# Rework of the expert loop's last unit and of the final normalisation: norm-weight broadcast through TensorE into PSUM, split last w3 load, reassigned banks for the last combine, halved output stores

A Trainium2 kernel in raw Bass, reviewed for correctness before it was run.

## The reference

~~~python
import math
import jax
import jax.numpy as jnp
from jax import lax
import numpy as np
D_MODEL = 1024
BATCH = 1
SEQ = 512
DEPTH = 1
FOX_HEADS = 4
FOX_HEAD_DIM = D_MODEL // 16
RET_HEADS = 4
RET_HEAD_DIM = D_MODEL // 16
GDN_HEADS = 4
GDN_HEAD_DIM = D_MODEL // 8
FOX_WIDTH = FOX_HEADS * FOX_HEAD_DIM
RET_WIDTH = RET_HEADS * RET_HEAD_DIM
GDN_WIDTH = GDN_HEADS * GDN_HEAD_DIM
D_MIX = FOX_WIDTH + RET_WIDTH + GDN_WIDTH
Q_BLOCK = 128
RET_CHUNK = 128
GDN_CHUNK = 64
CONV_WIDTH = 4
RET_ANGLE_BASE = 10000.0
N_GROUPS = 4
EXPERTS_PER_GROUP = 8
TOP_K_EXPERTS = 2
EXPERT_FF = D_MODEL // 4
NORM_EPS = 1e-6
IN_SPLITS = (FOX_WIDTH, FOX_WIDTH, FOX_WIDTH, FOX_HEADS,
             RET_WIDTH, RET_WIDTH, RET_WIDTH, RET_WIDTH,
             GDN_WIDTH, GDN_WIDTH, GDN_WIDTH, GDN_WIDTH, GDN_HEADS, GDN_HEADS)
D_IN = sum(IN_SPLITS)
kernel_name = "hybrid_fox_retnet_gdn_hmoe"
F32 = jnp.float32
def rms_norm(x, w):
    xf = x.astype(F32)
    y = xf * lax.rsqrt(jnp.mean(xf * xf, axis=-1, keepdims=True) + NORM_EPS)
    return (y * w.astype(F32)).astype(x.dtype)
def head_rms(t):
    return t * lax.rsqrt(jnp.mean(t * t, axis=-1, keepdims=True) + NORM_EPS)
def l2_normalize(t):
    return t * lax.rsqrt(jnp.sum(t * t, axis=-1, keepdims=True) + NORM_EPS)
def split_columns(y):
    cuts = np.cumsum(IN_SPLITS)[:-1].tolist()
    return jnp.split(y, cuts, axis=-1)
def to_heads(t, n_heads):
    b, s, _ = t.shape
    return t.reshape(b, s, n_heads, -1).transpose(0, 2, 1, 3)
def merge_heads(t):
    b, h, s, d = t.shape
    return t.transpose(0, 2, 1, 3).reshape(b, s, h * d)
def rotary(t, pos):
    d = t.shape[-1]
    inv = 1.0 / (RET_ANGLE_BASE ** jnp.linspace(0.0, 1.0, d // 2, dtype=F32))
    ang = pos[:, None] * inv[None, :]
    cos, sin = jnp.cos(ang), jnp.sin(ang)
    t1, t2 = t[..., : d // 2], t[..., d // 2:]
    return jnp.concatenate([t1 * cos - t2 * sin, t1 * sin + t2 * cos], axis=-1)
def fox_attention(q, k, v, log_f):
    b, h, s, d = q.shape
    scale = d ** -0.5
    c = jnp.cumsum(log_f, axis=-1)
    nb = s // Q_BLOCK
    qb = q.reshape(b, h, nb, Q_BLOCK, d).transpose(2, 0, 1, 3, 4)
    cb = c.reshape(b, h, nb, Q_BLOCK).transpose(2, 0, 1, 3)
    kpos = jnp.arange(s)
    def one_block(args):
        q_blk, c_blk, i = args
        logits = jnp.einsum("bhqd,bhkd->bhqk", q_blk, k) * scale + c_blk[..., None] - c[..., None, :]
        qpos = i * Q_BLOCK + jnp.arange(Q_BLOCK)
        logits = jnp.where(kpos[None, :] <= qpos[:, None], logits, -jnp.inf)
        p = jax.nn.softmax(logits, axis=-1)
        return jnp.einsum("bhqk,bhkd->bhqd", p, v)
    o = lax.map(one_block, (qb, cb, jnp.arange(nb)))
    return o.transpose(1, 2, 0, 3, 4).reshape(b, h, s, d)
def retention(q, k, v):
    b, h, s, dk = q.shape
    dv = v.shape[-1]
    C = RET_CHUNK
    n = s // C
    log_g = jnp.log1p(-jnp.exp2(-5.0 - jnp.arange(h, dtype=F32)))
    idx = jnp.arange(C, dtype=F32)
    rel = idx[:, None] - idx[None, :]
    dmat = jnp.where(rel[None] >= 0, jnp.exp(jnp.maximum(rel, 0.0)[None] * log_g[:, None, None]), 0.0)
    qc = q.reshape(b, h, n, C, dk)
    kc = k.reshape(b, h, n, C, dk)
    vc = v.reshape(b, h, n, C, dv)
    scores = jnp.einsum("bhnid,bhnjd->bhnij", qc, kc) * dmat[None, :, None]
    o_intra = jnp.einsum("bhnij,bhnjv->bhniv", scores, vc)
    k_w = kc * jnp.exp((C - 1 - idx)[None, :] * log_g[:, None])[None, :, None, :, None]
    chunk_kv = jnp.einsum("bhncd,bhncv->nbhdv", k_w, vc)
    chunk_decay = jnp.exp(C * log_g)[None, :, None, None]
    def step(state, kv):
        return state * chunk_decay + kv, state
    _, s_prev = lax.scan(step, jnp.zeros((b, h, dk, dv), F32), chunk_kv)
    q_w = qc * jnp.exp((idx + 1.0)[None, :] * log_g[:, None])[None, :, None, :, None]
    o_inter = jnp.einsum("bhncd,nbhdv->bhncv", q_w, s_prev)
    return (o_intra + o_inter).reshape(b, h, s, dv)
def causal_depthwise_conv(x, w):
    kw, ch = w.shape
    return lax.conv_general_dilated(
        x, w[:, None, :].astype(x.dtype), window_strides=(1,), padding=[(kw - 1, 0)],
        dimension_numbers=("NWC", "WIO", "NWC"), feature_group_count=ch)
def gated_delta_rule(q, k, v, g, beta):
    b, h, s, dk = q.shape
    dv = v.shape[-1]
    C = GDN_CHUNK
    n = s // C
    qc = (q * dk ** -0.5).reshape(b, h, n, C, dk)
    kc = k.reshape(b, h, n, C, dk)
    vc = v.reshape(b, h, n, C, dv)
    gc = jnp.cumsum(g.reshape(b, h, n, C), axis=-1)
    bc = beta.reshape(b, h, n, C, 1)
    idx = jnp.arange(C)
    incl = idx[:, None] >= idx[None, :]
    strict = idx[:, None] > idx[None, :]
    diff = gc[..., :, None] - gc[..., None, :]
    decay = jnp.where(incl, jnp.exp(jnp.where(incl, diff, 0.0)), 0.0)
    kb = kc * bc
    lower = jnp.where(strict, jnp.einsum("bhnid,bhnjd->bhnij", kb, kc) * decay, 0.0)
    a_mat = lower + jnp.eye(C, dtype=F32)
    rhs = jnp.concatenate([vc * bc, kb * jnp.exp(gc)[..., None]], axis=-1)
    sol = lax.linalg.triangular_solve(a_mat, rhs, left_side=True, lower=True, unit_diagonal=True)
    u0, w = sol[..., :dv], sol[..., dv:]
    attn = jnp.where(incl, jnp.einsum("bhnid,bhnjd->bhnij", qc, kc) * decay, 0.0)
    g_last = gc[..., -1]
    q_g = qc * jnp.exp(gc)[..., None]
    k_tail = kc * jnp.exp(g_last[..., None] - gc)[..., None]
    xs = (jnp.moveaxis(u0, 2, 0), jnp.moveaxis(w, 2, 0), jnp.moveaxis(attn, 2, 0),
          jnp.moveaxis(q_g, 2, 0), jnp.moveaxis(k_tail, 2, 0), jnp.moveaxis(g_last, 2, 0))
    def step(state, inp):
        u0_i, w_i, attn_i, q_i, k_i, gl_i = inp
        u = u0_i - jnp.einsum("bhcd,bhdv->bhcv", w_i, state)
        o = jnp.einsum("bhcd,bhdv->bhcv", q_i, state) + jnp.einsum("bhij,bhjv->bhiv", attn_i, u)
        state = state * jnp.exp(gl_i)[..., None, None] + jnp.einsum("bhcd,bhcv->bhdv", k_i, u)
        return state, o
    _, o = lax.scan(step, jnp.zeros((b, h, dk, dv), F32), xs)
    return jnp.moveaxis(o, 0, 2).reshape(b, h, s, dv)
def hybrid_mixer(h, w_in, fox_forget_bias, gdn_conv_w, gdn_a_log, gdn_dt_bias, gdn_norm_w, w_out):
    b, s, _ = h.shape
    y = jnp.einsum("bsd,dn->bsn", h, w_in)
    fq, fk, fv, ff, rq, rk, rv, rg, gq, gk, gv, gz, ga, gb = split_columns(y)
    log_f = jax.nn.log_sigmoid(ff.astype(F32) + fox_forget_bias.astype(F32)).transpose(0, 2, 1)
    o_fox = fox_attention(to_heads(fq, FOX_HEADS).astype(F32), to_heads(fk, FOX_HEADS).astype(F32),
                          to_heads(fv, FOX_HEADS).astype(F32), log_f)
    o_fox = merge_heads(o_fox)
    pos = jnp.arange(s, dtype=F32)
    rq_h = rotary(to_heads(rq, RET_HEADS).astype(F32), pos)
    rk_h = rotary(to_heads(rk, RET_HEADS).astype(F32), pos) * RET_HEAD_DIM ** -0.5
    o_ret = retention(rq_h, rk_h, to_heads(rv, RET_HEADS).astype(F32))
    o_ret = merge_heads(head_rms(o_ret)) * jax.nn.silu(rg.astype(F32))
    qkv = jnp.concatenate([gq, gk, gv], axis=-1).astype(F32)
    qkv = jax.nn.silu(causal_depthwise_conv(qkv, gdn_conv_w.astype(F32)))
    cq, ck, cv = jnp.split(qkv, [GDN_WIDTH, 2 * GDN_WIDTH], axis=-1)
    log_a = -jnp.exp(gdn_a_log.astype(F32)) * jax.nn.softplus(ga.astype(F32) + gdn_dt_bias.astype(F32))
    beta = jax.nn.sigmoid(gb.astype(F32))
    o_gdn = gated_delta_rule(l2_normalize(to_heads(cq, GDN_HEADS)), l2_normalize(to_heads(ck, GDN_HEADS)),
                             to_heads(cv, GDN_HEADS), log_a.transpose(0, 2, 1), beta.transpose(0, 2, 1))
    o_gdn = merge_heads(head_rms(o_gdn) * gdn_norm_w.astype(F32)) * jax.nn.silu(gz.astype(F32))
    mix = jnp.concatenate([o_fox, o_ret, o_gdn], axis=-1).astype(h.dtype)
    return jnp.einsum("bsm,md->bsd", mix, w_out).astype(h.dtype)
def hier_moe(h, rg_w, rg_b, re_w, re_b, w1, w3, w2):
    b, s, d = h.shape
    t = h.reshape(b * s, d)
    n_exp = N_GROUPS * EXPERTS_PER_GROUP
    grp_prob = jax.nn.softmax(jnp.einsum("td,dg->tg", t, rg_w).astype(F32) + rg_b.astype(F32), axis=-1)
    grp_p, grp_idx = lax.top_k(grp_prob, 1)
    exp_logits = jnp.einsum("td,dn->tn", t, re_w).astype(F32).reshape(-1, N_GROUPS, EXPERTS_PER_GROUP)
    exp_logits = exp_logits + re_b.astype(F32)
    sel = jnp.take_along_axis(exp_logits, grp_idx[:, :, None], axis=1)[:, 0]
    exp_p, exp_idx = lax.top_k(jax.nn.softmax(sel, axis=-1), TOP_K_EXPERTS)
    gate_w = grp_p * exp_p / jnp.sum(exp_p, axis=-1, keepdims=True)
    flat = grp_idx * EXPERTS_PER_GROUP + exp_idx
    gates = jnp.einsum("tk,tkn->tn", gate_w, jax.nn.one_hot(flat, n_exp, dtype=F32))
    gates = gates.reshape(-1, N_GROUPS, EXPERTS_PER_GROUP)
    out = jnp.zeros((t.shape[0], d), F32)
    for gi in range(N_GROUPS):
        a = jnp.einsum("td,edf->tef", t, w1[gi]).astype(F32)
        u = jnp.einsum("td,edf->tef", t, w3[gi]).astype(F32)
        hid = jax.nn.silu(a) * u * gates[:, gi, :, None]
        out = out + jnp.einsum("tef,efd->td", hid, w2[gi].astype(F32))
    return out.reshape(b, s, d).astype(h.dtype)
def setup_inputs(seed: int = 0) -> dict:
    key = jax.random.key(seed)
    ks = jax.random.split(key, 20)
    def nrm(k, shape, scale):
        return scale * jax.random.normal(k, shape, F32)
    x = jax.random.normal(ks[0], (BATCH, SEQ, D_MODEL), F32)
    norm1_w = 1.0 + nrm(ks[1], (DEPTH, D_MODEL), 0.02)
    w_in = nrm(ks[2], (DEPTH, D_MODEL, D_IN), D_MODEL ** -0.5)
    fox_forget_bias = jnp.linspace(1.0, 5.0, FOX_HEADS, dtype=F32)[None, :] + nrm(ks[3], (DEPTH, FOX_HEADS), 0.1)
    gdn_conv_w = nrm(ks[4], (DEPTH, CONV_WIDTH, 3 * GDN_WIDTH), CONV_WIDTH ** -0.5)
    gdn_a_log = jnp.log(jax.random.uniform(ks[5], (DEPTH, GDN_HEADS), F32, 1.0, 16.0))
    dt = jnp.exp(jax.random.uniform(ks[6], (DEPTH, GDN_HEADS), F32, math.log(1e-3), math.log(0.1)))
    gdn_dt_bias = dt + jnp.log(-jnp.expm1(-dt))
    gdn_norm_w = 1.0 + nrm(ks[7], (DEPTH, GDN_HEAD_DIM), 0.02)
    w_out = nrm(ks[8], (DEPTH, D_MIX, D_MODEL), D_MIX ** -0.5)
    norm2_w = 1.0 + nrm(ks[9], (DEPTH, D_MODEL), 0.02)
    router_group_w = nrm(ks[10], (DEPTH, D_MODEL, N_GROUPS), D_MODEL ** -0.5)
    router_group_b = nrm(ks[11], (DEPTH, N_GROUPS), 0.01)
    router_expert_w = nrm(ks[12], (DEPTH, D_MODEL, N_GROUPS * EXPERTS_PER_GROUP), D_MODEL ** -0.5)
    router_expert_b = nrm(ks[13], (DEPTH, N_GROUPS, EXPERTS_PER_GROUP), 0.01)
    expert_w1 = nrm(ks[14], (DEPTH, N_GROUPS, EXPERTS_PER_GROUP, D_MODEL, EXPERT_FF), D_MODEL ** -0.5)
    expert_w3 = nrm(ks[15], (DEPTH, N_GROUPS, EXPERTS_PER_GROUP, D_MODEL, EXPERT_FF), D_MODEL ** -0.5)
    expert_w2 = nrm(ks[16], (DEPTH, N_GROUPS, EXPERTS_PER_GROUP, EXPERT_FF, D_MODEL), EXPERT_FF ** -0.5)
    final_norm_w = 1.0 + nrm(ks[17], (D_MODEL,), 0.02)
    return {"x": x, "norm1_w": norm1_w, "w_in": w_in, "fox_forget_bias": fox_forget_bias,
            "gdn_conv_w": gdn_conv_w, "gdn_a_log": gdn_a_log, "gdn_dt_bias": gdn_dt_bias,
            "gdn_norm_w": gdn_norm_w, "w_out": w_out, "norm2_w": norm2_w,
            "router_group_w": router_group_w, "router_group_b": router_group_b,
            "router_expert_w": router_expert_w, "router_expert_b": router_expert_b,
            "expert_w1": expert_w1, "expert_w3": expert_w3, "expert_w2": expert_w2,
            "final_norm_w": final_norm_w}
def reference(x, norm1_w, w_in, fox_forget_bias, gdn_conv_w, gdn_a_log, gdn_dt_bias, gdn_norm_w,
              w_out, norm2_w, router_group_w, router_group_b, router_expert_w, router_expert_b,
              expert_w1, expert_w3, expert_w2, final_norm_w):
    for l in range(DEPTH):
        h = rms_norm(x, norm1_w[l])
        x = x + hybrid_mixer(h, w_in[l], fox_forget_bias[l], gdn_conv_w[l], gdn_a_log[l],
                             gdn_dt_bias[l], gdn_norm_w[l], w_out[l])
        h = rms_norm(x, norm2_w[l])
        x = x + hier_moe(h, router_group_w[l], router_group_b[l], router_expert_w[l], router_expert_b[l],
                         expert_w1[l], expert_w3[l], expert_w2[l])
    return rms_norm(x, final_norm_w)
_drawn_inputs = setup_inputs
def setup_inputs(seed=0):
    import zlib
    import numpy as np
    out = dict(_drawn_inputs(seed))
    spreads = {}
    factors = {'gdn_norm_w': 3.372,
     'router_group_b': 15.118,
     'router_expert_b': 13.492,
     'final_norm_w': 8.255,
     'norm2_w': 3.113}
    for name, (base, spread) in spreads.items():
        noise = np.random.default_rng([zlib.crc32(name.encode()), seed]).standard_normal(out[name].shape)
        drawn = base * np.exp(spread * noise) if base else spread * noise
        out[name] = jnp.asarray(drawn.astype(out[name].dtype))
    for name, factor in factors.items():
        out[name] = (out[name] * factor).astype(out[name].dtype)
    return out
~~~

## The kernel before

This version passed the check below.

Parts that the change does not touch are left out, as marked.

~~~python
from contextlib import ExitStack
import math
import numpy as np
import concourse.bass as bass
from concourse import mybir
F32 = mybir.dt.float32
F32R = mybir.dt.float32r
BF16 = mybir.dt.bfloat16
I32 = mybir.dt.int32
U32 = mybir.dt.uint32
ACT = mybir.ActivationFunctionType
ALU = mybir.AluOpType
AX_X = mybir.AxisListType.X
P = 128
D = 1024
S = 512
T = S // P
KC = D // P
HK = KC // 2
NH = 4
HD = 64
GW = NH * P
EPS = 1e-6
NG = 4
EG = 8
NE = NG * EG
FF = 256
CAP = 64
PAIRS = NE // 2
NEG = -1e30
LEVELS = 6
HB = P // 2
FQ, FK, FV, FFG = 0, 256, 512, 768
RQ, RK, RV, RG = 772, 1028, 1284, 1540
GQ, GK, GV, GZ, GA, GB = 1796, 2308, 2820, 3332, 3844, 3848
WMAX = 260
GROUPS = [("n", "zb", GZ + 260, 260), ("n", "fv", FV, 260),
# ... lines 38 to 41 left out
GIDX = {g[1]: i for i, g in enumerate(GROUPS)}
NIN = len(GROUPS)
GR_IN = 2 * NIN
OUTB = [(0, 512), (512, 256), (768, 256)]
NOUT = len(OUTB)
QUARTERS = [(0, 1), (4, 5), (6, 7), (2, 3)]
GRANULES = [(i // 2, i % 2, 2, tuple(range(i % 2 * HK, i % 2 * HK + HK)), GROUPS[i // 2][2], GROUPS[i // 2][3], GROUPS[i // 2][0])
# ... lines 49 to 51 left out
GR = len(GRANULES)
# ... lines 53 to 56 left out
AFTER = {g: [] for g in range(GR_IN)}
# ... lines 58 to 77 left out
FOX = [(u // T, u % T) for u in range(NH // 2 * T)]
NFOX = len(FOX)
KSTEPS = NFOX + 2
WS = {1: 1, 3: 2, 5: 3}
OO = {0: 0, 2: 1, 4: 2, 6: 3}
RS = {0: (0, 0), 1: (0, 2), 3: (2, 0), 4: (2, 2)}
RO = {2: 0, 5: 1}
RT = {3: 0, 6: 1}
MT = [4, 5, 6, 7, 2, 3]
PW = [S - j * P for j in range(T)]
POFF = [sum(PW[:j]) for j in range(T)]
# ... lines 89 to 142 left out
ORDER_A, ORDER_B = tensor_orders()
BANK = {}
# ... lines 145 to 155 left out
CONST = {}
# ... lines 157 to 162 left out
NCONST = _at
RING = 4096
NSTAY = CONST["tri"][0]
def constant_table():
# ... lines 167 to 198 left out
    put("iota", np.tile(np.arange(CAP).reshape(4, 16).T.ravel(), (P, 1)))
    put("tok1", pos + 1)
    put("thr", np.tile(np.arange(8) * CAP, (P, 1)))
    put("desc", np.tile(NE - np.arange(NE), (P, 1)))
    put("gdesc", np.tile(NG - np.arange(NG), (P, 1)))
# ... lines 204 to 206 left out
def build(nc, consts, x, n1w, w_in, foxb, convw, alog, dtb, gnw, w_out, n2w, rgw, rgb, rew, reb,
          ew1, ew3, ew2, fnw, out):
    KB = 1024
    BASE = RING + 128
# ... lines 211 to 213 left out
    RM = R2 + 29 * KB
# ... lines 215 to 220 left out
    with ExitStack() as ctx:
        def at(name, shape, offset, dt=F32):
            return nc.alloc_sbuf_tensor_at(name, shape, dt, offset=BASE + offset)
        def sem(name):
            return ctx.enter_context(nc.semaphore(name))
        arena = ctx.enter_context(nc.sbuf_tensor("arena", [P, (229344 - BASE) // 4 - 16], F32))
        CT = at("CT", [P, NCONST], C0)
# ... lines 228 to 241 left out
        PDT = at("PDT", [P, 4], q0 + 32)
        PAL = at("PAL", [P, 4], q0 + 64)
        PFB = at("PFB", [P, 4], q0 + 96)
        PRB = at("PRB", [P, NG + NE], q0 + 128)
        PCW = at("PCW", [P, 4, 12], q0 + 288)
        PGN = at("PGN", [P, P], q0 + 480)
# ... lines 248 to 277 left out
        FX = [R9 + (8 + 2 * i) * KB for i in range(6)] + [R1 + (20 + 2 * i) * KB for i in range(6)]
        Sx = [[at(f"Sx{i}{j}", [P, S], FX[j + 2 * i]) for j in range(2)] for i in range(2)]
        Pf = [[at(f"Pf{i}{j}", [P, S], FX[6 + j + 2 * i]) for j in range(2)] for i in range(2)]
        PT = [[at(f"PT{i}{j}", [P, T, P], FX[(4 if i == 0 else 10) + j]) for j in range(2)] for i in range(2)]
# ... lines 282 to 292 left out
        UP, DN = slice(0, HB), slice(HB, P)
# ... lines 294 to 313 left out
        GAB = sml(0, 32).rearrange("p (t n) -> p t n", t=T)
        FFT = sml(32, 16).rearrange("p (t n) -> p t n", t=T)
# ... lines 316 to 324 left out
        pb = [ctx.enter_context(nc.psum_tensor(f"bank{i}", [P, 512], F32)) for i in range(8)]
# ... lines 326 to 345 left out
        mixr_done = sem("mixr_done"); mixg_done = sem("mixg_done"); rk_done = sem("rk_done"); silu2_done = sem("silu2_done"); s_x2 = sem("s_x2in")
        s_out = sem("s_out")
        def psum(name):
            return pb[BANK[name][0]]
        def part(a, g):
            n, w = len(GRANULES[g][3]), GRANULES[g][5]
            if n == HK:
                return a[:, :, 0:w]
            return a.rearrange("p c n -> p (c n)")[:, 0:n * w].rearrange("p (c n) -> p c n", c=n)
        def out_chunks(n):
            c0, w = OUTB[n]
            return range(c0 // P, (c0 + w) // P)
        def vb4(name, r=slice(0, P)):
            return psum(name)[r, 0:NH * HB].rearrange("p (h n) -> p h n", h=NH)
        def wait_full(e, name):
# ... lines 361 to 365 left out
        def release(ins, name):
            return ins.then_inc(free[BANK[name][0]], 1)
        tcol = {"v0": 8, "v1": 10, "k0": 4, "k1": 6, "q0": 0, "q1": 2}
        CONVN = {"v0": 0, "v1": 2, "k0": 4, "k1": 6, "q0": 8, "q1": 10}
        x2 = at("x2", [P, T, D], R3)
        W1_AT = [125 * KB, 93 * KB, 29 * KB, R3]
        W3_AT = [141 * KB, 109 * KB, 45 * KB, 13 * KB]
        W2_AT = [157 * KB, 77 * KB, 61 * KB]
        x2T = at("x2T", [P, KC, S], R3 + 16 * KB)
        sqj = at("sqj", [P, 256], R3 + 32 * KB)
        rtA = at("rtA", [P, 1024], R3 + 32 * KB)
        rtB = at("rtB", [P, 1024], R3 + 36 * KB)
        fnb = at("fnb", [P, D], W3_AT[1])
        rw = at("rw", [P, KC, NG + NE], R3 + 40 * KB)
        n2p = at("n2p", [P, KC], R3 + 40 * KB + KC * (NG + NE) * 4)
        assert R3 + 40 * KB + KC * (NG + NE + 1) * 4 <= 229344 - BASE
        w1 = [at(f"w1_{i}", [P, 2, KC * FF], W1_AT[i]) for i in range(4)]
        w3 = [at(f"w3_{i}", [P, 2, KC * FF], W3_AT[i]) for i in range(4)]
        w2 = [at(f"w2_{i}", [P, 2, 2 * D], W2_AT[i]) for i in range(3)]
        xT = at("xT", [P, KC, P], 173 * KB)
        xg = [at(f"xg{i}", [P, D], R3 + (16 + 4 * i) * KB) for i in range(3)]
        oy0 = C0 + -(-NSTAY * 4 // 32) * 32
        oy = [at(f"oy{i}", [P, D], oy0 + 4 * i * KB) for i in range(2)]
        assert oy0 + 8 * KB <= W3_AT[3] <= C0 + CONST["dm"][0] * 4 + 8 * KB and C0 + CONST["dm"][0] * 4 <= W3_AT[3]
        sa = at("sa", [P, FF], R3 + 28 * KB)
        hid = at("hid", [P, 2, P], R3 + 29 * KB)
        hidT = at("hidT", [P, 2, P], R3 + 30 * KB)
        sel = at("sel", [P, T, 2, CAP], R3 + 36 * KB)
        sel1 = at("sel1", [P, T, 2, CAP], R3 + 29 * KB)
        ix0 = R3 + 41 * KB + 192
        emp = at("emp", [P, 1], ix0)
# ... lines 397 to 400 left out
        TG = at("TG", [P, T, PAIRS, 4], R3 + 38 * KB)
# ... lines 402 to 404 left out
        onesb = at("onesb", [P, P], R3 + 39 * KB + 512, BF16)
        yt = [at(f"yt{i}", [P, 2, D], W1_AT[2] + 8 * KB * i) for i in range(T)]
        jk = at("jk", [P, D], W1_AT[0])
        selT = at("selT", [P, S], W1_AT[0] + 4 * KB)
        zt = at("zt", [P, D], R3 + 32 * KB)
        rv4 = lambda a, n, w: (rtA if n == 0 else rtB)[:, a:a + T * w].rearrange("p (t n) -> p t n", t=T)
        Wt, rank, oh1, oh2, LG = rv4(0, 0, NE), rv4(128, 0, NE), rv4(256, 0, NE), rv4(384, 0, NE), rv4(512, 0, NG + NE)
        r1 = lambda i: rtA[:, 656 + 4 * i:660 + 4 * i]
        gm, gmx, gsum, gp, m1, m2, mm1, e2, den, gate0, gate1, ss2, r2, ssf, rf = (r1(i) for i in range(15))
        ssp = rtA[:, 740:756]
        Mc = rtA[:, 760:760 + (T + 1) * NE]
# ... lines 416 to 421 left out
        cbd = nc.dram_tensor("cbd", [2, NH * T, P], F32, kind="Internal")
        h2d = nc.dram_tensor("h2d", [S, D], F32, kind="Internal")
        yd = nc.dram_tensor("yd", [2 * S, D], F32, kind="Internal")
        w1v = ew1.rearrange("(a q) p n -> q p a n", a=2)
        w3v = ew3.rearrange("(a q) p n -> q p a n", a=2)
        w2v = ew2[0].rearrange("(a g) e (p c) d -> (g e) p a (c d)", a=2, c=2)
        outv = out[0].rearrange("(t p) d -> t p d", p=P)
        s_rw = sem("s_rw"); ss2_done = sem("ss2_done"); s_h2d = sem("s_h2d")
        rf_done = sem("rf_done"); one_set = sem("one_set"); pass_done = sem("pass_done"); rw_ready = sem("rw_ready"); lg_used = sem("lg_used"); ssp_done = sem("ssp_done"); ssp_sum = sem("ssp_sum"); r2_done = sem("r2_done")
        rexp_in = sem("rexp_in"); rexp_done = sem("rexp_done")
        m_done = sem("m_done"); route_done = sem("route_done")
        slots_freed = sem("slots_freed")
        w1_full = [sem(f"w1_full{i}") for i in range(4)]
        w3_full = [sem(f"w3_full{i}") for i in range(4)]
        w2_full = [sem(f"w2_full{i}") for i in range(3)]
        sel_ready = sem("sel_ready"); idx_full = sem("idx_full"); idx_ready = sem("idx_ready"); gathered = [sem(f"gathered{i}") for i in range(3)]
        xt_full = sem("xt_full"); xt_ready = sem("xt_ready"); up_full = sem("up_full"); gate_full = sem("gate_full"); sa_ready = sem("sa_ready"); loop_self = sem("loop_self"); next_rank = sem("next_rank"); pool_step = sem("pool_step")
        hid_ready = sem("hid_ready"); ht_full = sem("ht_full"); ht_ready = sem("ht_ready")
        oyA = sem("oyA"); oyB = sem("oyB"); scattered = [sem(f"scattered{i}") for i in range(2)]; s_fn = sem("s_fn")
        s_y = [sem(f"s_y{t}") for t in range(T)]
        s_zero = sem("s_zero"); zero_set = sem("zero_set"); gw_ready = sem("gw_ready"); tok_ready = sem("tok_ready"); rows_half = sem("rows_half"); w1_half = sem("w1_half")
        selt_full = sem("selt_full"); last_full = sem("last_full"); yy_done = sem("yy_done")
        LAST = [(0, 1), (2, 3), (4, 7), (5, 6)]
        acc_done = sem("acc_done")
        ssf_done = sem("ssf_done"); fin_done = sem("fin_done")
        def third(p, u):
            return p * (6 if u % 3 == 0 else 5) + u // 3
        def passes(e, unit, start, stop=None):
            start(0)
            e.wait_ge(route_done, 1)
            n = e.value_load(npi[0:1, 0:1], min_val=1, max_val=S // CAP)
            with e.Fori(0, n) as p:
                for u in range(PAIRS):
                    unit(p, u)
                if stop is not None:
                    stop(p)
                e.sem_inc(pass_done, 1)
                with e.If(p + 1 < n):
                    start(p + 1)
            return n
        def col(a, q):
            return a[:, bass.ds(q, 1)] if not isinstance(q, int) else a[:, q:q + 1]
        block = ctx.enter_context(nc.Block())
        @block.sync
        def _(sp):
            def tokens(t):
                sp.dma_start(X0[:, t, :], x[0, t * P:(t + 1) * P, :]).then_inc(s_x[t], 16)
            tokens(0)
# ... lines 470 to 502 left out
            def rows_in(t):
                sp.dma_start(gB[t], cbd.ap()[1:2, NH * t:NH * (t + 1), :].rearrange("o (a b) n -> o a b n", a=2).broadcast_to([P, 2, 2, P])
                             ).then_inc(s_gB[t], 16)
            sp.wait_ge(zero_set, 1)
            for g in range(3, GR_IN + 4):
                granule(g)
# ... lines 509 to 518 left out
                if 4 <= g < 12:
                    sp.dma_start(yd.ap().rearrange("(a p) d -> a p d", p=P)[g - 4], zt[:, :]).then_inc(s_zero, 16)
            def residual(t):
                sp.dma_start(x2[:, t, :], x[0, t * P:(t + 1) * P, :]).then_inc(s_x2, 16)
            def load_w1(u):
                sp.dma_start(w1[u % 4][:, :, :], w1v[u]).then_inc(w1_full[u % 4], 16)
            def load_w3(u):
                sp.dma_start(w3[u % 4][:, :, :], w3v[u]).then_inc(w3_full[u % 4], 16)
            def load_w2(u):
                sp.dma_start(w2[u % 3][:, :, :], w2v[u]).then_inc(w2_full[u % 3], 16)
# ... lines 529 to 538 left out
            load_w1(0)
            load_w3(0)
            granule(GR_IN + 4)
            sp.wait_ge(mixg_done, NH)
            sp.dma_start(n2p[:, :], n2w[0].rearrange("(c p) -> p c", p=P),
                         allow_slow_non_contiguous=True).then_inc(s_rw, 16)
            sp.dma_start(rw[:, :, 0:NG], rgw[0].rearrange("(c p) g -> p c g", p=P)).then_inc(s_rw, 16)
            sp.dma_start(rw[:, :, NG:], rew[0].rearrange("(c p) g -> p c g", p=P)).then_inc(s_rw, 16)
# ... lines 547 to 550 left out
            load_w1(1)
            load_w3(1)
            for n in range(NOUT):
                if n == NOUT - 1:
                    sp.wait_ge(half_used, PART_DONE[GR - 2])
                    load_w2(1)
                for t in range(T):
                    wait_read(sp, ("y", NIN + n, t))
                cs = slice(OUTB[n][0], sum(OUTB[n]))
                sp.dma_start(h2d.ap().rearrange("(t p) d -> p t d", p=P)[:, :, cs], x2[:, :, cs]).then_inc(s_h2d, 16)
            sp.wait_ge(slots_freed, 3)
            load_w1(2)
            load_w3(2)
            load_w2(2)
            sp.wait_ge(s_h2d, 16 * NOUT)
            sp.wait_ge(ssp_done, 1)
            wait_read(sp, ("hTl",))
            wait_read(sp, ("hT", KC - 2))
            wait_read(sp, ("hT", KC - 1))
            sp.wait_ge(rows_half, 1)
            sp.dma_start(w1[3][:, 0, :], w1v[3][:, 0, :]).then_inc(w1_half, 16)
            sp.wait_ge(xt_full, 2)
            sp.dma_start(w1[3][:, 1, :], w1v[3][:, 1, :]).then_inc(w1_full[3], 16)
            sp.wait_ge(route_done, 1)
            n = sp.value_load(npi[0:1, 0:1], min_val=1, max_val=S // CAP)
            with sp.Fori(0, n) as p:
                for u in range(PAIRS - 3):
                    U = p * PAIRS + u
                    if u < 4:
                        sp.wait_ge(gate_full, U + 2)
                        load_w1(u + 4)
                        sp.wait_ge(up_full, U + 2)
                        load_w3(u + 4)
                    sp.wait_ge(slots_freed, U + 4)
                    load_w2(u + 3)
                    if 4 <= u < PAIRS - 4:
                        load_w1(u + 4)
                        load_w3(u + 4)
                with sp.If(p + 1 < n):
                    sp.wait_ge(slots_freed, p * PAIRS + PAIRS + 3)
                    for u in range(4):
                        load_w1(u)
                        load_w3(u)
                    for u in range(3):
                        load_w2(u)
            sp.wait_ge(slots_freed, n * PAIRS + 1)
            sp.dma_start(fnb[:, :], fnw.rearrange("(a d) -> a d", a=1).broadcast_to([P, D])).then_inc(s_fn, 16)
            sp.wait_ge(scattered[0], n * 128 + 16)
            sp.wait_ge(scattered[1], n * 128)
            for t in range(T):
                sp.dma_start(yt[t][:, :, :], yd.ap().rearrange("(k t p) d -> t p k d", k=2, p=P)[t]).then_inc(s_y[t], 16)
            for t in range(T):
                sp.wait_ge(fin_done, t + 1)
                sp.dma_start(outv[t], yt[t][:, 1, :]).then_inc(s_out, 16)
            sp.wait_ge(s_out, 16 * T)
        @block.tensor
        def _(pe):
            order = {0: list(ORDER_A), 1: list(ORDER_B)}
            def begin(name):
                b, n = BANK[name]
                assert order[b // 4].pop(0) == name, name
                if n:
                    pe.wait_ge(free[b], n)
                return pb[b]
            def end(ins, name):
                ins.then_inc(full[BANK[name][0]], 1)
            def granule(g, ready=None, between=None):
# ... lines 618 to 620 left out
                for b in range(T if kind == "n" else 2):
                    name = ("y", n, b)
                    if ready is not None:
                        ready(b)
                    ps = begin(name) if at == 0 else psum(name)
                    if g == 0:
                        wait_read(pe, ("xT", b, 0))
                        wait_read(pe, ("xT", b, 1))
                    for c, kc in enumerate(chunks):
                        if kind == "n":
                            tk = slice(b * P, (b + 1) * P)
                            o = ps[:, 0:w]
                            terms = ((hHi[:, kc, tk], hi[:, c, :]), (hHi[:, kc, tk], lo[:, c, :]),
                                     (hLo[:, kc, tk], hi[:, c, :]))
                        else:
                            ch = slice(b * P, (b + 1) * P)
                            o = ps[:, :]
                            terms = ((hi[:, c, ch], hHi[:, kc, :]), (hi[:, c, ch], hLo[:, kc, :]),
                                     (lo[:, c, ch], hHi[:, kc, :]))
                        for i, (l, r) in enumerate(terms):
                            m = pe.matmul(o, l, r, start=(at == 0 and c == 0 and i == 0),
                                          stop=(at == parts - 1 and kc == chunks[-1] and i == 2), skip_group_check=True)
# ... lines 643 to 926 left out
            def start(p):
                if isinstance(p, int):
                    pe.wait_ge(sel_ready, 1)
                    pe.wait_ge(xt_ready, 2)
                    first_rows((0, 1)).then_inc(rows_half, 1)
                    pe.wait_ge(sel_ready, 2)
                    pe.wait_ge(tok_ready, 1)
                    columns(sel1, 1, 4, 0, 1).then_inc(idx_full, 1)
                    first_rows((2, 3)).then_inc(xt_full, 1)
                    pe.wait_ge(gw_ready, 1)
                    pe.wait_ge(idx_ready, 2)
                    columns(sel, 0, 0, 0, 4)
# ... lines 939 to 943 left out
            def unit(p, u):
                U, s = p * PAIRS + u, u % 3
                if u == 3:
                    pe.wait_ge(w1_half, 16)
                pe.wait_ge(xt_ready, 2 * U + 4)
                pe.wait_ge(w1_full[u % 4], (p * 4 + u // 4) * 16 + 16)
                pe.wait_ge(sa_ready, U + 1)
                for c in range(KC):
                    for e in range(2):
                        r = slice(e * CAP, (e + 1) * CAP)
                        m = pe.matmul(pb[3][r, 0:FF], xT[:, c, r], w1[u % 4][:, e, c * FF:(c + 1) * FF],
                                      start=(c == 0), stop=(c == KC - 1), skip_group_check=True)
                m.then_inc(gate_full, 1)
                if u == 0:
                    indices(U + 2, 2)
                if u == PAIRS - 1:
                    pe.wait_ge(idx_ready, U + 2)
                    for t in range(T):
                        m = pe.transpose(pb[0][:, t * P:(t + 1) * P], sel[:, t, :, :].rearrange("p a n -> p (a n)"), ident)
                    m.then_inc(selt_full, 1)
                pe.wait_ge(w3_full[u % 4], (p * 4 + u // 4) * 16 + 16)
                pe.wait_ge(hid_ready, U + 1)
                for c in range(KC):
                    for e in range(2):
                        r = slice(e * CAP, (e + 1) * CAP)
                        m = pe.matmul(pb[7][r, 0:FF], xT[:, c, r], w3[u % 4][:, e, c * FF:(c + 1) * FF],
                                      start=(c == 0), stop=(c == KC - 1), skip_group_check=True)
                m.then_inc(up_full, 1)
                if u + 1 < PAIRS:
                    turn(U + 1, (u + 1) % 3, third(p, u + 1))
                pe.wait_ge(hid_ready, U + 2)
                pe.wait_ge(ht_ready, U + 1)
                for c in range(2):
                    m = pe.transpose(pb[4][:, c * P:(c + 1) * P], hid[:, c, :], ident)
                m.then_inc(ht_full, 1)
                if u + 3 < PAIRS:
# ... lines 980 to 984 left out
                for n in range(2):
                    for c in range(2):
                        for e in range(2):
                            r = slice(e * CAP, (e + 1) * CAP)
                            m = pe.matmul(pb[5 + n][r, :], hidT[:, c, r],
                                          w2[s][:, e, c * D + n * 512:c * D + (n + 1) * 512],
                                          start=(c == 0), stop=(c == 1), skip_group_check=True)
                m.then_inc(slots_freed, 1)
            n = passes(pe, unit, start)
            for t in range(T):
                for i, b in enumerate(LAST[t]):
                    if t == 0:
                        pe.wait_ge((oyA, oyB)[i], n * PAIRS + 1)
                    m = pe.matmul(pb[b][:, :], selT[:, t * P:(t + 1) * P], oy[1][:, i * 512:(i + 1) * 512], start=True, stop=True)
                m.then_inc(last_full, 1)
        def weight_high(e, g):
            e.wait_ge(raw_full[g % 3], 16 * (g // 3 + 1))
            if g >= 2:
                used = PART_DONE[g - 2]
                if isinstance(used, int):
                    e.wait_ge(half_used, used)
                else:
                    wait_full(e, used)
            e.activation(part(whi[g % 2], g), part(raw[g % 3], g), ACT.Copy).then_inc(whi_done, 1)
        @block.scalar
        def _(act):
# ... lines 1011 to 1031 left out
            wait_full(act, ("par",))
            release(act.activation(PCW[:, :, :].rearrange("p k b -> p (k b)"), pb[BANK[("par",)][0]][:, 0:48], ACT.Copy), ("par",))
            squares(1)
            weight_high(act, 0)
# ... lines 1036 to 1098 left out
            def task(k):
# ... lines 1100 to 1111 left out
                elif k[0] == "ssT" and k[1] == 1:
                    act.wait_ge(ss_read, 2)
                    act.activation(rks, ssk, ACT.Sqrt, bias=eps)
                    act.activation(rqs[:, :], ssq, ACT.Sqrt, scale=float(P), bias=const("eps128")).then_inc(root_done, 1)
                elif k[0] == "decx":
                    for t in (k[1], k[1] + 1):
# ... lines 1118 to 1243 left out
            def turned(U):
# ... lines 1245 to 1248 left out
                m.then_inc(xt_ready, 1)
            def unit(p, u):
                U, s = p * PAIRS + u, u % 3
                act.wait_ge(gate_full, U + 2)
                if u == 0:
                    act.wait_ge(idx_ready, U + 3)
                act.activation(sa[:, :], pb[3][:, 0:FF], ACT.Silu, scale=slot[:, u, 0:1]).then_inc(sa_ready, 1)
                if u == PAIRS - 1:
                    act.wait_ge(selt_full, p + 1)
                    act.activation(selT[:, :], pb[0][:, :], ACT.Copy)
                act.wait_ge(ht_full, U + 2)
                act.activation(hidT[:, :, :], pb[4][:, 0:2 * P].rearrange("p (c n) -> p c n", n=P), ACT.Copy).then_inc(ht_ready, 1)
                if u + 1 < PAIRS:
                    turned(U + 1)
            passes(act, unit, lambda p: turned(p * PAIRS))
            act.activation(PDT[0:1, 0:1], eps[0:1, :], ACT.Sqrt)
            for t in range(T):
                act.wait_ge(acc_done, t + 1)
                act.activation(jk[:, :], yt[t][:, 0, :], ACT.Square, accum_out=ssf[:, t:t + 1]).then_inc(ssf_done, 1)
                act.wait_ge(ssf_done, 2 * t + 1)
                act.activation(ssf[:, t:t + 1], ssf[:, t:t + 1], ACT.Sqrt, scale=1.0 / D, bias=eps).then_inc(ssf_done, 1)
        @block.gpsimd
        def _(pool):
# ... lines 1272 to 1345 left out
            for k in range(2):
                pool.dma_start(oy[k][:, 0:KC], fnw.rearrange("(p c) -> p c", c=KC)).then_inc(scattered[k], 16)
            pool.wait_ge(s_h2d, 16 * NOUT)
            def gather(U, s, ready=2):
# ... lines 1350 to 1354 left out
            def scatter(U, o):
# ... lines 1356 to 1358 left out
                pool.indirect_dma_start(yd.ap()[:, :],
                                        bass.IndirectOffsetOnAxis(ap=dst_i[o][:, 0:1].bitcast(U32), axis=0),
                                        oy[o][:, :], None, bounds_check=2 * S - 1, oob_is_err=False).then_inc(scattered[o], 16)
            def unit(p, u):
                U, s = p * PAIRS + u, u % 3
                if u < PAIRS - 1:
                    scatter(U, u % 2)
                if u + 3 < PAIRS:
                    gather(U + 3, s)
            def start(p):
                if isinstance(p, int):
                    gather(1, 1, ready=1)
                    gather(0, 0, ready=3)
                else:
                    scatter(p * PAIRS - 1, 1)
                    for k in range(2):
                        gather(p * PAIRS + k, k)
                gather(p * PAIRS + 2, 2)
            n = passes(pool, unit, start)
            for t in (1, 3):
                pool.wait_ge(s_y[t], 16)
                pool.tensor_tensor(yt[t][:, 0, :], yt[t][:, 0, :], yt[t][:, 1, :], ALU.add).then_inc(yy_done, 1)
        @block.vector
        def _(dve):
            cnt = [0]
            def link(ins):
                cnt[0] += 1
                ins.then_inc(dve_self, 1)
                dve.wait_ge(dve_self, cnt[0])
            def v4(name):
                return psum(name)[:, :].rearrange("p (h n) -> p h n", h=NH)
            dve.memset(rs[0:1, 0:1], 1.0).then_inc(one_set, 1)
            dve.memset(zt[:, :], 0.0).then_inc(zero_set, 1)
            for i in range(2):
                dve.memset(Um[i][DN, :, UP], 0.0)
# ... lines 1394 to 1401 left out
            def token_low(t):
                for i in range(2):
                    name = ("xT", t, i)
                    dve.wait_ge(hhi_done, 2 * t + i + 1)
                    tk = slice(t * P, (t + 1) * P)
                    cs = slice(4 * i, 4 * i + 4)
                    j = dve.tensor_tensor(hLo[:, cs, tk], psum(name)[:, :].rearrange("p (c n) -> p c n", n=P),
                                          hHi[:, cs, tk].bitcast(F32), ALU.subtract)
                    release(j, name)
            normalize(0)
# ... lines 1412 to 1466 left out
            def task(k):
# ... lines 1468 to 1471 left out
                elif k[0] == "gcum":
                    wait_full(dve, k)
                    dve.tensor_copy(cum, psum(k)[:, 0:48]).then_inc(cum_done, 1)
                    dve.tensor_copy(rowsG, psum(k)[0:16, 64:192])
                    dve.tensor_scalar(rowsF, psum(k)[0:16, 192:320], -float(HD ** 0.5), None, ALU.mult).then_inc(rows_done, 1)
                    dve.wait_ge(cum_done, 1)
                    release(dve.tensor_tensor(tl, cum[:, 16:32], cum[:, 0:16], ALU.subtract), k)
# ... lines 1479 to 1509 left out
                elif k[0] == "ktv":
                    h = k[1]
                    if h == 0:
                        dve.wait_ge(s_zero, 16 * 2 * T)
                    name = ("kt", h)
                    wait_full(dve, name)
# ... lines 1516 to 1575 left out
            for k in range(KSTEPS):
                if k < NFOX:
                    pr, t = FOX[k]
                    w = (t + 1) * P
                    for i in range(2):
# ... lines 1581 to 1592 left out
                        dve.wait_ge(free[BANK[name][0]], BANK[name][1] + 1)
                        dve.tensor_scalar(nmx[:, u:u + 1], mx[:, u:u + 1], -float(HD ** -0.5), None, ALU.mult).then_inc(sx_ready, 1)
                if k in WS:
                    n = WS[k]
# ... lines 1597 to 1738 left out
            def token_columns():
# ... lines 1740 to 1743 left out
                w4 = Wt.rearrange("p t (a u) -> p t a u", a=2)
                dve.tensor_tensor(TG[:, :, :, 0], w4[:, :, 0, :], w4[:, :, 1, :], ALU.add).then_inc(tok_ready, 1)
            def passes_needed():
                link(dve.tensor_reduce(cmax, psum(("rank",))[:, T * NE:(T + 1) * NE], AX_X, ALU.max))
# ... lines 1748 to 1759 left out
            def gate_columns():
# ... lines 1761 to 1766 left out
                link(dve.tensor_tensor(us, us, TG[:, :, :, 2], ALU.add))
                dve.tensor_tensor(TG[:, :, :, 2], us, TG[:, :, :, 1], ALU.mult).then_inc(gw_ready, 1)
            def one_hots(U, q, rows=sel):
                if rows is sel:
# ... lines 1771 to 1773 left out
                it = const("iota").unsqueeze(1).broadcast_to([P, 2 * T, CAP]).rearrange("p (t e) n -> p t e n", t=T)
                dve.tensor_tensor(rows[:, :, :, :], it, ev.broadcast_to([P, T, 2, CAP]), ALU.is_equal).then_inc(sel_ready, 1)
            def token_numbers(q, s, at, step, turned):
                link2(dve.tensor_scalar(emp[:, :], pb[0][:, at:at + 1], 0.0, 4.0 * 2 * S, ALU.is_equal, ALU.mult), step + 1)
# ... lines 1778 to 1781 left out
            def entries(U, q, s, turned):
                dve.wait_ge(idx_full, U + 2)
                dve.tensor_copy(slot[:, q, 0:3], pb[0][:, 1:4])
                token_numbers(q, s, 0, U * 2, turned)
            def turned(U):
                dve.wait_ge(xt_full, U + 2)
                dve.wait_ge(up_full, U + 1)
                dve.tensor_tensor(xT[:, 4:8, :], pb[2][:, :].rearrange("p (c n) -> p c n", n=P),
                                  n2p[:, 4:8].unsqueeze(2).broadcast_to([P, HK, P]), ALU.mult).then_inc(xt_ready, 1)
            def link2(ins, n):
                ins.then_inc(loop_self, 1)
                dve.wait_ge(loop_self, n)
            def unit(p, u):
                U, s = p * PAIRS + u, u % 3
                dve.wait_ge(sa_ready, U + 2)
                dve.wait_ge(up_full, U + 2)
                dve.wait_ge(ht_full, U + 1)
                v = lambda a: a.rearrange("q (p c) -> q p c", c=2)
                dve.scalar_tensor_tensor(out=hid[:, :, :].rearrange("q c p -> q p c"), in0=v(pb[7][:, 0:FF]),
                                         scalar=slot[:, u, 1:2], in1=v(sa[:, :]), op0=ALU.mult,
                                         op1=ALU.mult).then_inc(hid_ready, 1)
# ... lines 1803 to 1806 left out
                if u + 3 < PAIRS:
                    entries(U + 3, u + 3, s, U + 1)
                if u + 4 < PAIRS:
                    one_hots(U + 4, u + 4)
                dve.wait_ge(slots_freed, U + 4)
                o = u % 2
                dve.wait_ge(scattered[o], (p * 8 + u // 2) * 16 + 16)
                dve.tensor_copy(dst_i[o][:, :], dsts[:, u:u + 1])
                for i, done in enumerate((oyA, oyB)):
                    cs = slice(i * 512, (i + 1) * 512)
                    dve.scalar_tensor_tensor(out=oy[o][:, cs], in0=xg[s][:, cs], scalar=slot[:, u, 2:3], in1=pb[5 + i][:, :],
                                             op0=ALU.mult, op1=ALU.add).then_inc(done, 1)
            def stop(p):
                dve.tensor_scalar(rank, rank, -float(CAP), None, ALU.add).then_inc(next_rank, 1)
                dve.wait_ge(next_rank, p + 1)
            def start(p):
                if isinstance(p, int):
                    one_hots(0, 0)
                    one_hots(1, 1, sel1)
                    token_columns()
                    choice_weights()
                    dve.wait_ge(idx_full, 2)
                    token_numbers(1, 1, 4, 0, 0)
                    gate_columns()
                    passes_needed()
                    turned(0)
                    dve.wait_ge(idx_full, 3)
                    dve.tensor_copy(slot[:, 0:2, 0:3], pb[0][:, 0:8].rearrange("p (k n) -> p k n", k=2)[:, :, 1:4])
                    token_numbers(0, 0, 0, 2, 0)
                else:
                    for k in range(2):
                        one_hots(p * PAIRS + k, k)
                        entries(p * PAIRS + k, k, k, p * PAIRS)
                    turned(p * PAIRS)
                one_hots(p * PAIRS + 2, 2)
                entries(p * PAIRS + 2, 2, 2, p * PAIRS)
                one_hots(p * PAIRS + 3, 3)
            passes(dve, unit, start, stop)
            dve.wait_ge(s_fn, 16)
            def finish(t):
                dve.wait_ge(ssf_done, 2 * t + 2)
                dve.reciprocal(rf[:, t:t + 1], ssf[:, t:t + 1]).then_inc(rf_done, 1)
                dve.wait_ge(rf_done, t + 1)
                dve.scalar_tensor_tensor(out=yt[t][:, 1, :], in0=yt[t][:, 0, :], scalar=rf[:, t:t + 1], in1=fnb[:, :],
                                         op0=ALU.mult, op1=ALU.mult).then_inc(fin_done, 1)
            for t in range(T):
                if t % 2:
                    dve.wait_ge(yy_done, t // 2 + 1)
                else:
                    dve.wait_ge(s_y[t], 16)
                    link(dve.tensor_tensor(yt[t][:, 0, :], yt[t][:, 0, :], yt[t][:, 1, :], ALU.add))
                dve.wait_ge(last_full, t + 1)
                for i, b in enumerate(LAST[t]):
                    cs = slice(i * 512, (i + 1) * 512)
                    j = dve.tensor_tensor(yt[t][:, 0, cs], pb[b][:, :], yt[t][:, 0, cs], ALU.add)
                j.then_inc(acc_done, 1)
                if t:
                    finish(t - 1)
            finish(T - 1)
_INS = ["x", "norm1_w", "w_in", "fox_forget_bias", "gdn_conv_w", "gdn_a_log", "gdn_dt_bias", "gdn_norm_w", "w_out",
        "norm2_w", "router_group_w", "router_group_b", "router_expert_w", "router_expert_b",
        "expert_w1", "expert_w3", "expert_w2", "final_norm_w"]
_OUTS = [((1, S, D), "float32")]
def kernel(**inputs):
# ... lines 1871 to 1877 left out
    args = [nc.dram_tensor("const_dram", table.shape, _mybir.dt.from_np(table.dtype), kind="ExternalInput").ap()]
    for name in _INS:
        a = _np.asarray(inputs[name])
        if name in ("expert_w1", "expert_w3"):
            a = a.reshape(NE, KC, P, FF).transpose(0, 2, 1, 3).reshape(NE, P, KC * FF)
        a = _np.ascontiguousarray(a)
        arrays[f"in_{name}_dram"] = a
        args.append(nc.dram_tensor(f"in_{name}_dram", a.shape, _mybir.dt.from_np(a.dtype), kind="ExternalInput").ap())
    for i, (shape, dtype) in enumerate(_OUTS):
        dt = _mybir.dt.from_np(_np.dtype(dtype))
        args.append(nc.dram_tensor(f"out_{i}_dram", shape, dt, kind="ExternalOutput").ap())
# ... lines 1889 to 1892 left out
~~~

## The change

The change shortens the kernel's tail. The final norm weight is loaded early as eight rows of 128 and spread over all partitions by one-hot matmuls into two idle PSUM banks, replacing a late broadcast DMA. The last unit's w3 load is cut into two halves so its up projection can start sooner, and each output tile is normalised and stored in halves. GpSimd takes over all four sums of the two expert rows, and the rank update runs only when another pass follows.

~~~diff
--- before.py
+++ after.py
@@ -374,9 +374,9 @@
         x2T = at("x2T", [P, KC, S], R3 + 16 * KB)
         sqj = at("sqj", [P, 256], R3 + 32 * KB)
         rtA = at("rtA", [P, 1024], R3 + 32 * KB)
         rtB = at("rtB", [P, 1024], R3 + 36 * KB)
-        fnb = at("fnb", [P, D], W3_AT[1])
+        fnr = at("fnr", [KC, P], 177 * KB)
         rw = at("rw", [P, KC, NG + NE], R3 + 40 * KB)
         n2p = at("n2p", [P, KC], R3 + 40 * KB + KC * (NG + NE) * 4)
         assert R3 + 40 * KB + KC * (NG + NE + 1) * 4 <= 229344 - BASE
         w1 = [at(f"w1_{i}", [P, 2, KC * FF], W1_AT[i]) for i in range(4)]
@@ -438,24 +438,23 @@
         xt_full = sem("xt_full"); xt_ready = sem("xt_ready"); up_full = sem("up_full"); gate_full = sem("gate_full"); sa_ready = sem("sa_ready"); loop_self = sem("loop_self"); next_rank = sem("next_rank"); pool_step = sem("pool_step")
         hid_ready = sem("hid_ready"); ht_full = sem("ht_full"); ht_ready = sem("ht_ready")
         oyA = sem("oyA"); oyB = sem("oyB"); scattered = [sem(f"scattered{i}") for i in range(2)]; s_fn = sem("s_fn")
         s_y = [sem(f"s_y{t}") for t in range(T)]
-        s_zero = sem("s_zero"); zero_set = sem("zero_set"); gw_ready = sem("gw_ready"); tok_ready = sem("tok_ready"); rows_half = sem("rows_half"); w1_half = sem("w1_half")
+        s_zero = sem("s_zero"); zero_set = sem("zero_set"); gw_ready = sem("gw_ready"); tok_ready = sem("tok_ready"); rows_half = sem("rows_half"); w3_half = sem("w3_half"); fn_full = sem("fn_full"); w1_half = sem("w1_half")
         selt_full = sem("selt_full"); last_full = sem("last_full"); yy_done = sem("yy_done")
-        LAST = [(0, 1), (2, 3), (4, 7), (5, 6)]
+        FNB = (1, 2)
+        LAST = [(0, 3), (4, 7), (5, 6), (0, 3)]
         acc_done = sem("acc_done")
         ssf_done = sem("ssf_done"); fin_done = sem("fin_done")
         def third(p, u):
             return p * (6 if u % 3 == 0 else 5) + u // 3
-        def passes(e, unit, start, stop=None):
+        def passes(e, unit, start):
             start(0)
             e.wait_ge(route_done, 1)
             n = e.value_load(npi[0:1, 0:1], min_val=1, max_val=S // CAP)
             with e.Fori(0, n) as p:
                 for u in range(PAIRS):
                     unit(p, u)
-                if stop is not None:
-                    stop(p)
                 e.sem_inc(pass_done, 1)
                 with e.If(p + 1 < n):
                     start(p + 1)
             return n
@@ -570,8 +569,9 @@
             sp.wait_ge(rows_half, 1)
             sp.dma_start(w1[3][:, 0, :], w1v[3][:, 0, :]).then_inc(w1_half, 16)
             sp.wait_ge(xt_full, 2)
             sp.dma_start(w1[3][:, 1, :], w1v[3][:, 1, :]).then_inc(w1_full[3], 16)
+            sp.dma_start(fnr[:, :], fnw.rearrange("(c p) -> c p", p=P)).then_inc(s_fn, 16)
             sp.wait_ge(route_done, 1)
             n = sp.value_load(npi[0:1, 0:1], min_val=1, max_val=S // CAP)
             with sp.Fori(0, n) as p:
                 for u in range(PAIRS - 3):
@@ -584,26 +584,33 @@
                     sp.wait_ge(slots_freed, U + 4)
                     load_w2(u + 3)
                     if 4 <= u < PAIRS - 4:
                         load_w1(u + 4)
-                        load_w3(u + 4)
+                        if u + 4 < PAIRS - 1:
+                            load_w3(u + 4)
+                        else:
+                            h = slice(0, HK * FF)
+                            sp.dma_start(w3[3][:, :, h], w3v[PAIRS - 1][:, :, h]).then_inc(w3_half, 16)
+                            h = slice(HK * FF, KC * FF)
+                            sp.dma_start(w3[3][:, :, h], w3v[PAIRS - 1][:, :, h]).then_inc(w3_full[3], 16)
                 with sp.If(p + 1 < n):
                     sp.wait_ge(slots_freed, p * PAIRS + PAIRS + 3)
                     for u in range(4):
                         load_w1(u)
                         load_w3(u)
                     for u in range(3):
                         load_w2(u)
             sp.wait_ge(slots_freed, n * PAIRS + 1)
-            sp.dma_start(fnb[:, :], fnw.rearrange("(a d) -> a d", a=1).broadcast_to([P, D])).then_inc(s_fn, 16)
             sp.wait_ge(scattered[0], n * 128 + 16)
             sp.wait_ge(scattered[1], n * 128)
             for t in range(T):
                 sp.dma_start(yt[t][:, :, :], yd.ap().rearrange("(k t p) d -> t p k d", k=2, p=P)[t]).then_inc(s_y[t], 16)
             for t in range(T):
-                sp.wait_ge(fin_done, t + 1)
-                sp.dma_start(outv[t], yt[t][:, 1, :]).then_inc(s_out, 16)
-            sp.wait_ge(s_out, 16 * T)
+                for i in range(2):
+                    sp.wait_ge(fin_done, 2 * t + i + 1)
+                    cs = slice(i * 512, (i + 1) * 512)
+                    sp.dma_start(outv[t][:, cs], yt[t][:, 1, cs]).then_inc(s_out, 16)
+            sp.wait_ge(s_out, 32 * T)
         @block.tensor
         def _(pe):
             order = {0: list(ORDER_A), 1: list(ORDER_B)}
             def begin(name):
@@ -960,11 +967,22 @@
                     pe.wait_ge(idx_ready, U + 2)
                     for t in range(T):
                         m = pe.transpose(pb[0][:, t * P:(t + 1) * P], sel[:, t, :, :].rearrange("p a n -> p (a n)"), ident)
                     m.then_inc(selt_full, 1)
-                pe.wait_ge(w3_full[u % 4], (p * 4 + u // 4) * 16 + 16)
+                    pe.wait_ge(s_fn, 16)
+                    for c in range(KC):
+                        m = pe.matmul(pb[FNB[c // HK]][:, (c % HK) * P:(c % HK + 1) * P],
+                                      ident[0:KC, c:c + 1].broadcast_to([KC, P]), fnr[:, :], start=True, stop=True,
+                                      skip_group_check=True)
+                    m.then_inc(fn_full, 1)
+                if u < PAIRS - 1:
+                    pe.wait_ge(w3_full[u % 4], (p * 4 + u // 4) * 16 + 16)
+                else:
+                    pe.wait_ge(w3_half, p * 16 + 16)
                 pe.wait_ge(hid_ready, U + 1)
                 for c in range(KC):
+                    if u == PAIRS - 1 and c == HK:
+                        pe.wait_ge(w3_full[3], (p * 4 + 3) * 16 + 16)
                     for e in range(2):
                         r = slice(e * CAP, (e + 1) * CAP)
                         m = pe.matmul(pb[7][r, 0:FF], xT[:, c, r], w3[u % 4][:, e, c * FF:(c + 1) * FF],
                                       start=(c == 0), stop=(c == KC - 1), skip_group_check=True)
@@ -994,8 +1012,10 @@
             for t in range(T):
                 for i, b in enumerate(LAST[t]):
                     if t == 0:
                         pe.wait_ge((oyA, oyB)[i], n * PAIRS + 1)
+                    if t == T - 1 and i == 0:
+                        pe.wait_ge(acc_done, 1)
                     m = pe.matmul(pb[b][:, :], selT[:, t * P:(t + 1) * P], oy[1][:, i * 512:(i + 1) * 512], start=True, stop=True)
                 m.then_inc(last_full, 1)
         def weight_high(e, g):
             e.wait_ge(raw_full[g % 3], 16 * (g // 3 + 1))
@@ -1374,9 +1394,9 @@
                     for k in range(2):
                         gather(p * PAIRS + k, k)
                 gather(p * PAIRS + 2, 2)
             n = passes(pool, unit, start)
-            for t in (1, 3):
+            for t in range(T):
                 pool.wait_ge(s_y[t], 16)
                 pool.tensor_tensor(yt[t][:, 0, :], yt[t][:, 0, :], yt[t][:, 1, :], ALU.add).then_inc(yy_done, 1)
         @block.vector
         def _(dve):
@@ -1815,11 +1835,8 @@
                 for i, done in enumerate((oyA, oyB)):
                     cs = slice(i * 512, (i + 1) * 512)
                     dve.scalar_tensor_tensor(out=oy[o][:, cs], in0=xg[s][:, cs], scalar=slot[:, u, 2:3], in1=pb[5 + i][:, :],
                                              op0=ALU.mult, op1=ALU.add).then_inc(done, 1)
-            def stop(p):
-                dve.tensor_scalar(rank, rank, -float(CAP), None, ALU.add).then_inc(next_rank, 1)
-                dve.wait_ge(next_rank, p + 1)
             def start(p):
                 if isinstance(p, int):
                     one_hots(0, 0)
                     one_hots(1, 1, sel1)
@@ -1833,29 +1850,29 @@
                     dve.wait_ge(idx_full, 3)
                     dve.tensor_copy(slot[:, 0:2, 0:3], pb[0][:, 0:8].rearrange("p (k n) -> p k n", k=2)[:, :, 1:4])
                     token_numbers(0, 0, 0, 2, 0)
                 else:
+                    dve.tensor_scalar(rank, rank, -float(CAP), None, ALU.add).then_inc(next_rank, 1)
+                    dve.wait_ge(next_rank, p)
                     for k in range(2):
                         one_hots(p * PAIRS + k, k)
                         entries(p * PAIRS + k, k, k, p * PAIRS)
                     turned(p * PAIRS)
                 one_hots(p * PAIRS + 2, 2)
                 entries(p * PAIRS + 2, 2, 2, p * PAIRS)
                 one_hots(p * PAIRS + 3, 3)
-            passes(dve, unit, start, stop)
-            dve.wait_ge(s_fn, 16)
+            passes(dve, unit, start)
+            dve.wait_ge(fn_full, 1)
             def finish(t):
                 dve.wait_ge(ssf_done, 2 * t + 2)
                 dve.reciprocal(rf[:, t:t + 1], ssf[:, t:t + 1]).then_inc(rf_done, 1)
                 dve.wait_ge(rf_done, t + 1)
-                dve.scalar_tensor_tensor(out=yt[t][:, 1, :], in0=yt[t][:, 0, :], scalar=rf[:, t:t + 1], in1=fnb[:, :],
-                                         op0=ALU.mult, op1=ALU.mult).then_inc(fin_done, 1)
+                for i, b in enumerate(FNB):
+                    cs = slice(i * 512, (i + 1) * 512)
+                    dve.scalar_tensor_tensor(out=yt[t][:, 1, cs], in0=yt[t][:, 0, cs], scalar=rf[:, t:t + 1], in1=pb[b][:, :],
+                                             op0=ALU.mult, op1=ALU.mult).then_inc(fin_done, 1)
             for t in range(T):
-                if t % 2:
-                    dve.wait_ge(yy_done, t // 2 + 1)
-                else:
-                    dve.wait_ge(s_y[t], 16)
-                    link(dve.tensor_tensor(yt[t][:, 0, :], yt[t][:, 0, :], yt[t][:, 1, :], ALU.add))
+                dve.wait_ge(yy_done, t + 1)
                 dve.wait_ge(last_full, t + 1)
                 for i, b in enumerate(LAST[t]):
                     cs = slice(i * 512, (i + 1) * 512)
                     j = dve.tensor_tensor(yt[t][:, 0, cs], pb[b][:, :], yt[t][:, 0, cs], ALU.add)
~~~

## The check

The check is the build for the chip, then a run in the instruction-level simulator with its race detector on. The run must end, and the outputs must be finite and agree with the reference within bounds. The ways it can end:

A. it passes
B. a data race: two accesses to the same memory (SBUF, PSUM or DRAM) that nothing orders, a PSUM bank conflict among them
C. a semaphore race: a wait that different increments can meet, or an increment or clear that is not ordered with a wait and can change what the wait sees
D. deadlock or hang: instructions wait on each other for ever, whether the build finds the cycle, the simulator stops, or the run times out
E. NaN or inf turns up in an output or on the way
F. wrong values: finite, but they differ from the reference by more than the check allows
G. a read of memory that was never written or still holds another tile's data, or an access out of bounds
H. the build refuses the kernel: no space, an operand or instruction that the hardware rules do not allow, or a check of the builder such as low-precision accumulation
I. the chip stops the program with an error

## The review, before the run

**Banks 1 and 2 (`FNB`).** The earlier contents are the turned tokens. VectorE reads `pb[2]` in `turned`; ScalarE's half, not shown, is presumably `pb[1]`. The last turn is for U=15 and is issued in unit 14. PE opens unit 15 with `pe.wait_ge(xt_ready, 2 * U + 4)`, which is 34: two initial increments plus two for each of 16 turns. Both readers have therefore finished before the weight matmuls write.

No turn follows in that pass. With a second pass, the new turn overwrites the banks and the last unit rewrites them. VectorE reads them only after `dve.wait_ge(fn_full, 1)`. On a later pass that wait is stale, but VectorE has by then waited on `up_full` and `slots_freed` from later PE instructions of the same unit. Closed.

**Broadcast matmul.** `ident[0:KC, c:c+1].broadcast_to([KC, P])` is an [8, 128] stationary operand with ones in row c. The product is therefore `fnr[c, :]` on all partitions. With `"(c p) -> c p"`, chunks 0–3 fill bank 1 and 4–7 fill bank 2, matching the 512-column `cs`. Each matmul has `start=True`. The Trainium skill's PSUM page says this clears written-bits over the bank but not data, so the four column blocks survive. The zero step on the stationary operand is a small build risk.

**`LAST` = [(0,3),(4,7),(5,6),(0,3)].**
- Banks 0 and 3 at t=0: the `selT` copy and the Silu precede ScalarE's `hidT` copy, which the last down projection depends on.
- Banks 4 and 7: their readers finished before the last down projection.
- Banks 5 and 6: ordered by the `oyA`/`oyB` waits at `n * PAIRS + 1`.
- Reuse of 0 and 3 at t=3: PE waits `acc_done` ≥ 1, which is set on the second of VectorE's two adds at t=0, so both reads are done.

There is no cycle. That add needs `last_full` 1, `yy_done` 1 and `fn_full` 1, all produced without t=3.

**w3 halves.** u=11 is the only trip with u+4=15. The halves are columns 0–1023 and 1024–2047, and chunk c uses `c * FF`, so c<4 is the first half. `w3_half` gets 16 per pass against `p * 16 + 16`. `w3_full[3]` gets loads 3, 7, 11 and the second half of 15: 64 per pass against `(p * 4 + 3) * 16 + 16`. The slot is overwritten after `slots_freed` U+4, when unit 11 is finished. Unit 11 already waited for 48, so no earlier load is in flight on that semaphore.

**Tail counts.** `fin_done` rises by 2 per tile against `2 * t + i + 1`. `s_out` receives 8 × 16 = 128 = `32 * T`. `yy_done` is raised only by Pool, four times, and VectorE waits t+1. VectorE writes `yt[t][:, 1, cs]` only after Pool's read of it. The final product has one PSUM tensor input, which is legal.

**Reuse of expert memory by `yt`.** This is unchanged. `scattered[0]` at `n * 128 + 16` implies unit 14 is complete, so w1[2] and w3[2] are free.

**Rank update.** It moves from every pass's end into the next pass's start, ahead of `one_hots`. `next_rank` reaches p on the p-th call, matching `wait_ge(next_rank, p)`. All uses shown are on VectorE, in order. Skipping it after the last pass loses nothing.

**`fnr` placement, the least trusted place.** `xT` ends exactly at 177 KB and `fnr` occupies 177–177.5 KB on partitions 0–7. `R3` is not shown. The assert bounds it by about 178.69 KB, and the index tiles beyond `R3 + 41 * KB + 192` push it slightly lower. A value of 178 KB fits and leaves a 1 KB gap. If `R3` were 177 KB, `fnr` would overwrite `w1[3]`. Earlier mixer data at that address should be dead once `sp.wait_ge(xt_full, 2)` passes. PE waits `s_fn` 16 before reading, and all eight rows are written.

**Numerics.** Selecting with a one-hot fp32 operand adds only zeros, so the weight should come through unchanged.

Chances: A 83, B 5, C 1, D 2, E 1, F 3, G 1, H 4, I 0.

Forecast: A

## The result

The version passed the check. It also gave the right result on a Trainium2 chip.

## Which parts matter

Each of these was run through the same check:

- the change without its part at lines 603 to 998 (from `sp.wait_ge(fin_done, t + 1)`) of the kernel before: deadlocked ("DeadlockException: Deadlock detected! / simulate(): machine quiescent with 17 timeline(s) still parked — deadlock: /   core 0 I-494: parked on SemWait { wait: SyncWait { sync_type: semaphore, id: 248, ant_name: Some("fin_done"), wait_mode: sem_ge_imm, wait_value: Some(1), wait_reg: None }, receive_overhead_ns: 0 }")

## Why

The version passed and was also right on a Trainium2 chip. One run with a part left out bears on the change.

**`fn_full`.** In code order, SP first waits for `fin_done` at its first output store. VectorE raises `fin_done` only in `finish`, which comes after `dve.wait_ge(fn_full, 1)`. PE raises `fn_full` only after the one-hot matmuls of the last unit, `m.then_inc(fn_full, 1)`.

The run without the change's part at lines 603 to 998 keeps VectorE's wait and drops PE's increment. It deadlocked, with a core 0 timeline parked on `fin_done` at value 1. By the code, SP waits for VectorE, and VectorE waits for a PE increment that no longer exists. The message prints one of 17 parked timelines, so VectorE's place is inferred.

**Banks 1 and 2.** The weight overwrites the turned tokens there (VectorE's read of bank 2 is printed; ScalarE's read, taken to be of bank 1, is not). `pe.wait_ge(xt_ready, 2 * U + 4)` asks for 34 at U=15 on the first pass: two initial increments plus two for each of 16 turns. The last turn's readers are therefore done. `LAST` no longer names banks 1 and 2, so the final combine leaves the weight in place. Keeping `LAST` as it was would have overwritten it during t=0 and t=1 (not run).

With further passes the `fn_full` wait is met early. VectorE's `up_full` wait in the last unit still follows the new weight matmuls, because PE raises `up_full` after them.

**Four column blocks per bank.** Each matmul has `start=True`. The Trainium skill's page "PSUM — Partial Sum Buffer" says that this clears written-bits and leaves data outside the output alone. Nothing accumulates across blocks, so all four survive.

**Banks 0 and 3 used twice.** At t=0, bank 3 was last read by the Silu. PE's `pe.wait_ge(hid_ready, U + 2)` covers that read, since VectorE forms `hid` after `sa_ready`. At t=3, PE waits `acc_done` ≥ 1, set on the second of VectorE's two adds for t=0. Without that wait, PE could replace the t=0 product before VectorE read it (not run alone; the deadlocked run lacks it too but reports only the hang).

**Split w3 load.** The halves use separate semaphores. `w3_half` gains 16 per pass. `w3_full[3]` gains 64: loads 3, 7, 11 and the second half of 15. Chunks 0 to 3 lie in columns 0 to 1023, and `c == HK` waits for the rest. Putting both halves on `w3_full[3]` would raise it by 80 per pass against waits written for 64, so a wait could pass before its data landed (not run).

**Tail counts.** Each tile raises `fin_done` twice, against `2 * t + i + 1`. The eight stores give 128, which is `32 * T`. Pool raises `yy_done` four times, and VectorE waits `t + 1`.

**Not settled.** `R3` is left out, so the distance between `fnr` and `w1[3]` cannot be read; the pass shows only that no damage was found in that run. The number of passes in the checked run is not shown, so the moved rank update may not have been exercised. No run isolates the bank choice, the w3 split or the moved sums.

## On a chip

The right result on a chip was reported, so that step is closed for the inputs used there. By the same PSUM page, two engines touching one bank and quadrant at once raise an error and can corrupt data. The reused banks therefore still depend on the semaphore waits in the code under timings that were not run.

## The review in hindsight

The forecast of a pass was right. The deciding steps were the count of `xt_ready` to 34 before the weight matmuls, and the trace of `acc_done` from VectorE's second add at t=0 to PE's write at t=3. The review also checked that this wait closes no cycle, naming `fn_full` 1 among its needs; the run with PE's part left out is consistent with that dependency.

One argument was right but rested on a line that is not printed. For bank 3 the review relied on the last down projection depending on the `hidT` copy, and PE's wait for that copy is not among the printed lines. The printed `pe.wait_ge(hid_ready, U + 2)` already closes bank 3, because `hid` is made after `sa_ready`. Bank 0's `selT` copy does need the unprinted wait.

The distrust of `fnr`'s address was reasonable, since `R3` is not printed.

## What to carry to other kernels

When a broadcast moves from a DMA to TensorE, follow the chain from the new producer's increment to the final store: the run above that kept the wait and lost the increment hung at the first output. When PSUM banks change roles, list the last reader and the last writer of each bank and the wait that covers each, for every use. When a load is split in two and each half is waited for separately while both may be in flight, give each half its own semaphore and recount every wait over all passes; the Trainium skill's DMA page says that two transfers in flight on one semaphore can satisfy a wait before the first has landed.
